# Sample-attention inputs loaded once for all eight sequences, with the outputs gathered in the query buffer and stored once

A Trainium2 kernel in raw Bass, reviewed for correctness before it was run.

## The reference

~~~python
import math
import jax, jax.numpy as jnp
from jax import lax
import numpy as np
D_MODEL = 2048
BATCH = 1
SEQ = 512
DEPTH = 1
DEC_BATCH = 8
DEC_SEQ = 8
PAST_LEN = 2048
PAGE_SIZE = 128
ATT_HEADS = 16
ATT_HEAD_DIM = 64
D_ATT = ATT_HEADS * ATT_HEAD_DIM
Q_BLOCK = 128
D_SSM = D_MODEL
SSM_HEAD_DIM = 64
SSM_HEADS = D_SSM // SSM_HEAD_DIM
SSM_GROUPS = 8
SSM_STATE = 128
CONV_WIDTH = 4
CONV_DIM = D_SSM + 2 * SSM_GROUPS * SSM_STATE
SSD_CHUNK = 128
PEER_HEADS = 8
N_KEYS = 128
N_EXPERTS = N_KEYS * N_KEYS
PK_DIM = 256
PK_HALF = PK_DIM // 2
PK_TOPK = 16
PEER_BLOCK = 128
IN_SIZES = (D_ATT, D_ATT, D_ATT, ATT_HEADS, D_SSM, CONV_DIM, SSM_HEADS, D_MODEL, D_MODEL)
N_IN = 3 * D_ATT + ATT_HEADS + D_SSM + CONV_DIM + SSM_HEADS + 2 * D_MODEL
DEEPNORM_ALPHA = (2 * DEPTH) ** 0.25
DEEPNORM_BETA = (8 * DEPTH) ** -0.25
NORM_EPS = 1e-5
CACHE_FORGET_BIAS = 7.0
kernel_name = 'fox_mamba2_peer_hybrid_step'
def layer_norm(x, g, b):
    xf = x.astype(jnp.float32)
    mu = jnp.mean(xf, -1, keepdims=True)
    var = jnp.mean(jnp.square(xf - mu), -1, keepdims=True)
    return ((xf - mu) * lax.rsqrt(var + NORM_EPS)).astype(x.dtype) * g + b
def split_in(u):
    offs, acc = [], 0
    for s in IN_SIZES[:-1]:
        acc += s
        offs.append(acc)
    return jnp.split(u, offs, axis=-1)
def mixer_inputs(x, w_in, b_fgate):
    bsz, l = x.shape[:2]
    q, k, v, fg, z, xbc, dt_raw, ga, gs = split_in(x @ w_in)
    shp = (bsz, l, ATT_HEADS, ATT_HEAD_DIM)
    logf = jax.nn.log_sigmoid(fg.astype(jnp.float32) + b_fgate)
    return q.reshape(shp), k.reshape(shp), v.reshape(shp), logf, z, xbc, dt_raw, ga, gs
def fox_prompt(q, k, v, logf):
    b, s, h, dh = q.shape
    scale = dh ** -0.5
    cum_t = jnp.transpose(lax.cumsum(logf, axis=1), (0, 2, 1))
    kpos = jnp.arange(s)
    def block(i):
        start = i * Q_BLOCK
        qb = lax.dynamic_slice_in_dim(q, start, Q_BLOCK, axis=1)
        cq = lax.dynamic_slice_in_dim(cum_t, start, Q_BLOCK, axis=2)
        logits = jnp.einsum('bqhd,bkhd->bhqk', qb, k).astype(jnp.float32) * scale
        logits = logits + cq[..., :, None] - cum_t[..., None, :]
        qpos = start + jnp.arange(Q_BLOCK)
        logits = jnp.where(kpos[None, :] <= qpos[:, None], logits, -jnp.inf)
        p = jax.nn.softmax(logits, axis=-1).astype(v.dtype)
        return jnp.einsum('bhqk,bkhd->bqhd', p, v)
    out = lax.map(block, jnp.arange(s // Q_BLOCK))
    return jnp.moveaxis(out, 0, 1).reshape(b, s, h, dh)
def fox_sample(q, k, v, logf, k_past, v_past, logf_past):
    l = q.shape[1]
    past = k_past.shape[1]
    scale = q.shape[-1] ** -0.5
    lp32 = logf_past.astype(jnp.float32)
    rev = lax.cumsum(lp32, axis=1, reverse=True) - lp32
    rev_t = jnp.transpose(rev, (0, 2, 1))
    cn_t = jnp.transpose(lax.cumsum(logf, axis=1), (0, 2, 1))
    lg_past = jnp.einsum('bqhd,bkhd->bhqk', q, k_past).astype(jnp.float32) * scale
    lg_past = lg_past + cn_t[..., :, None] + rev_t[..., None, :]
    lg_new = jnp.einsum('bqhd,bkhd->bhqk', q, k).astype(jnp.float32) * scale
    lg_new = lg_new + cn_t[..., :, None] - cn_t[..., None, :]
    causal = jnp.tril(jnp.ones((l, l), dtype=bool))
    lg_new = jnp.where(causal, lg_new, -jnp.inf)
    p = jax.nn.softmax(jnp.concatenate([lg_past, lg_new], axis=-1), axis=-1).astype(v.dtype)
    return (jnp.einsum('bhqk,bkhd->bqhd', p[..., :past], v_past)
            + jnp.einsum('bhqk,bkhd->bqhd', p[..., past:], v))
def causal_conv(xbc, buf, w, b):
    l = xbc.shape[1]
    xp = jnp.concatenate([buf.astype(xbc.dtype), xbc], axis=1)
    y = b
    for j in range(CONV_WIDTH):
        y = y + w[j] * xp[:, j:j + l]
    return jax.nn.silu(y), xp[:, l:]
def ssd(x, dt, a, bm, cm, h0):
    bsz, l = x.shape[:2]
    t = math.gcd(SSD_CHUNK, l)
    nc = l // t
    r = SSM_HEADS // SSM_GROUPS
    xc = (x * dt[..., None]).reshape(bsz, nc, t, SSM_GROUPS, r, SSM_HEAD_DIM)
    cs = lax.cumsum((dt * a).reshape(bsz, nc, t, SSM_GROUPS, r), axis=2)
    bc = bm.reshape(bsz, nc, t, SSM_GROUPS, SSM_STATE)
    cc = cm.reshape(bsz, nc, t, SSM_GROUPS, SSM_STATE)
    seg = cs[:, :, :, None] - cs[:, :, None, :]
    causal = jnp.tril(jnp.ones((t, t), dtype=bool))[:, :, None, None]
    decay = jnp.where(causal, jnp.exp(jnp.where(causal, seg, 0.0)), 0.0)
    cb = jnp.einsum('bctgn,bcsgn->bctsg', cc, bc)
    y_diag = jnp.einsum('bctsg,bctsgr,bcsgrp->bctgrp', cb, decay, xc)
    decay_end = jnp.exp(cs[:, :, -1:] - cs)
    states = jnp.einsum('bcsgn,bcsgr,bcsgrp->bcgrpn', bc, decay_end, xc)
    chunk_decay = jnp.exp(cs[:, :, -1])
    def step(h, inp):
        st, dec = inp
        return h * dec[..., None, None] + st, h
    h0g = h0.reshape(bsz, SSM_GROUPS, r, SSM_HEAD_DIM, SSM_STATE)
    h_fin, h_prev = lax.scan(step, h0g, (jnp.moveaxis(states, 1, 0), jnp.moveaxis(chunk_decay, 1, 0)))
    h_prev = jnp.moveaxis(h_prev, 0, 1)
    y_off = jnp.einsum('bctgn,bcgrpn,bctgr->bctgrp', cc, h_prev, jnp.exp(cs))
    y = (y_diag + y_off).reshape(bsz, l, SSM_HEADS, SSM_HEAD_DIM)
    return y, h_fin.reshape(bsz, SSM_HEADS, SSM_HEAD_DIM, SSM_STATE)
def mamba_branch(z, xbc, dt_raw, conv_buf, h0, conv_w, conv_b, dt_bias, a_log, d_skip, norm_w):
    bsz, l = z.shape[:2]
    xbc, new_buf = causal_conv(xbc, conv_buf, conv_w, conv_b)
    xs, bm, cm = jnp.split(xbc, [D_SSM, D_SSM + SSM_GROUPS * SSM_STATE], axis=-1)
    xs = xs.reshape(bsz, l, SSM_HEADS, SSM_HEAD_DIM)
    dt = jax.nn.softplus(dt_raw.astype(jnp.float32) + dt_bias)
    a = -jnp.exp(a_log.astype(jnp.float32))
    y, h_new = ssd(xs, dt, a, bm.reshape(bsz, l, SSM_GROUPS, SSM_STATE),
                   cm.reshape(bsz, l, SSM_GROUPS, SSM_STATE), h0.astype(jnp.float32))
    y = (y + d_skip[:, None] * xs).reshape(bsz, l, D_SSM) * jax.nn.silu(z)
    yg = y.reshape(bsz, l, SSM_GROUPS, D_SSM // SSM_GROUPS).astype(jnp.float32)
    yg = yg * lax.rsqrt(jnp.mean(jnp.square(yg), -1, keepdims=True) + NORM_EPS)
    return yg.reshape(bsz, l, D_SSM).astype(z.dtype) * norm_w, new_buf, h_new
def merge_branches(x, att, ssm, ga, gs, w_br_att, w_br_ssm, w_out, g, b):
    bsz, l = x.shape[:2]
    mixed = (jax.nn.sigmoid(ga) * (att.reshape(bsz, l, D_ATT) @ w_br_att)
             + jax.nn.sigmoid(gs) * (ssm @ w_br_ssm))
    return layer_norm(DEEPNORM_ALPHA * x + mixed @ w_out, g, b)
def peer(x, w_query, sub_keys, expert_u, expert_v):
    shp = x.shape
    xt = x.reshape(-1, D_MODEL)
    n = xt.shape[0]
    n_pad = -(-n // PEER_BLOCK) * PEER_BLOCK
    xt = jnp.pad(xt, ((0, n_pad - n), (0, 0)))
    def block(xb):
        tn = xb.shape[0]
        q = (xb @ w_query).reshape(tn, PEER_HEADS, 2, PK_HALF)
        s = jnp.einsum('thkd,hknd->thkn', q, sub_keys).astype(jnp.float32)
        top_s, top_i = lax.top_k(s, PK_TOPK)
        cand_s = (top_s[:, :, 0, :, None] + top_s[:, :, 1, None, :]).reshape(tn, PEER_HEADS, PK_TOPK * PK_TOPK)
        cand_i = (top_i[:, :, 0, :, None] * N_KEYS + top_i[:, :, 1, None, :]).reshape(tn, PEER_HEADS, PK_TOPK * PK_TOPK)
        best_s, best_j = lax.top_k(cand_s, PK_TOPK)
        experts = jnp.take_along_axis(cand_i, best_j, axis=-1)
        gates = jax.nn.softmax(best_s, axis=-1).astype(xb.dtype)
        act = jax.nn.gelu(jnp.einsum('thkd,td->thk', expert_u[experts], xb), approximate=False)
        return jnp.einsum('thk,thkd->td', gates * act, expert_v[experts])
    out = lax.map(block, xt.reshape(-1, PEER_BLOCK, D_MODEL))
    return out.reshape(n_pad, D_MODEL)[:n].reshape(shp)
def setup_inputs(seed: int = 0) -> dict:
    key = jax.random.key(seed)
    ks = jax.random.split(key, 32)
    f32 = jnp.float32
    n_pages = PAST_LEN // PAGE_SIZE
    n_pool = (5 * DEC_BATCH * n_pages + 3) // 4
    def nrm(k, shape, s=1.0):
        return s * jax.random.normal(k, shape, f32)
    x_prompt = nrm(ks[0], (BATCH, SEQ, D_MODEL))
    x_sample = nrm(ks[1], (DEC_BATCH, DEC_SEQ, D_MODEL))
    cache_k = nrm(ks[2], (DEPTH, n_pool, PAGE_SIZE, ATT_HEADS, ATT_HEAD_DIM))
    cache_v = nrm(ks[3], (DEPTH, n_pool, PAGE_SIZE, ATT_HEADS, ATT_HEAD_DIM))
    cache_logf = jax.nn.log_sigmoid(CACHE_FORGET_BIAS + nrm(ks[4], (DEPTH, n_pool, PAGE_SIZE, ATT_HEADS), 0.5))
    state_ssm = nrm(ks[5], (DEPTH, DEC_BATCH, SSM_HEADS, SSM_HEAD_DIM, SSM_STATE), 0.1)
    state_conv = nrm(ks[6], (DEPTH, DEC_BATCH, CONV_WIDTH - 1, CONV_DIM))
    page_table = jax.random.permutation(ks[7], n_pool)[: DEC_BATCH * n_pages].reshape(DEC_BATCH, n_pages).astype(jnp.int32)
    w_in = nrm(ks[8], (DEPTH, D_MODEL, N_IN), D_MODEL ** -0.5)
    b_fgate = jax.random.uniform(ks[9], (DEPTH, ATT_HEADS), f32, 1.0, 4.0)
    conv_w = nrm(ks[10], (DEPTH, CONV_WIDTH, CONV_DIM), CONV_WIDTH ** -0.5)
    conv_b = nrm(ks[11], (DEPTH, CONV_DIM), 0.01)
    dt0 = jnp.exp(jax.random.uniform(ks[12], (DEPTH, SSM_HEADS), f32, math.log(1e-3), math.log(1e-1)))
    dt_bias = dt0 + jnp.log(-jnp.expm1(-dt0))
    a_log = jnp.log(jax.random.uniform(ks[13], (DEPTH, SSM_HEADS), f32, 1.0, 16.0))
    d_skip = 1.0 + nrm(ks[14], (DEPTH, SSM_HEADS), 0.1)
    ssm_norm_w = 1.0 + nrm(ks[15], (DEPTH, D_SSM), 0.1)
    w_br_att = nrm(ks[16], (DEPTH, D_ATT, D_MODEL), D_ATT ** -0.5)
    w_br_ssm = nrm(ks[17], (DEPTH, D_SSM, D_MODEL), D_SSM ** -0.5)
    w_out = nrm(ks[18], (DEPTH, D_MODEL, D_MODEL), DEEPNORM_BETA * D_MODEL ** -0.5)
    ln1_g = 1.0 + nrm(ks[19], (DEPTH, D_MODEL), 0.1)
    ln1_b = nrm(ks[20], (DEPTH, D_MODEL), 0.01)
    w_query = nrm(ks[21], (DEPTH, D_MODEL, PEER_HEADS * PK_DIM), D_MODEL ** -0.5)
    sub_keys = nrm(ks[22], (DEPTH, PEER_HEADS, 2, N_KEYS, PK_HALF), PK_HALF ** -0.5)
    expert_u = nrm(ks[23], (DEPTH, N_EXPERTS, D_MODEL), D_MODEL ** -0.5)
    expert_v = nrm(ks[24], (DEPTH, N_EXPERTS, D_MODEL), DEEPNORM_BETA)
    ln2_g = 1.0 + nrm(ks[25], (DEPTH, D_MODEL), 0.1)
    ln2_b = nrm(ks[26], (DEPTH, D_MODEL), 0.01)
    return {'x_prompt': x_prompt, 'x_sample': x_sample, 'cache_k': cache_k, 'cache_v': cache_v,
            'cache_logf': cache_logf, 'state_ssm': state_ssm, 'state_conv': state_conv,
            'page_table': page_table, 'w_in': w_in, 'b_fgate': b_fgate, 'conv_w': conv_w,
            'conv_b': conv_b, 'dt_bias': dt_bias, 'a_log': a_log, 'd_skip': d_skip,
            'ssm_norm_w': ssm_norm_w, 'w_br_att': w_br_att, 'w_br_ssm': w_br_ssm, 'w_out': w_out,
            'ln1_g': ln1_g, 'ln1_b': ln1_b, 'w_query': w_query, 'sub_keys': sub_keys,
            'expert_u': expert_u, 'expert_v': expert_v, 'ln2_g': ln2_g, 'ln2_b': ln2_b}
def reference(x_prompt, x_sample, cache_k, cache_v, cache_logf, state_ssm, state_conv, page_table,
              w_in, b_fgate, conv_w, conv_b, dt_bias, a_log, d_skip, ssm_norm_w,
              w_br_att, w_br_ssm, w_out, ln1_g, ln1_b, w_query, sub_keys, expert_u, expert_v,
              ln2_g, ln2_b):
    n_seq = x_prompt.shape[0]
    dec_b = x_sample.shape[0]
    xp, xs = x_prompt, x_sample
    kp_l, vp_l, fp_l, hp_l, cp_l = [], [], [], [], []
    ks_l, vs_l, fs_l, hs_l, cs_l = [], [], [], [], []
    for i in range(DEPTH):
        ssm_w = (conv_w[i], conv_b[i], dt_bias[i], a_log[i], d_skip[i], ssm_norm_w[i])
        merge_w = (w_br_att[i], w_br_ssm[i], w_out[i], ln1_g[i], ln1_b[i])
        peer_w = (w_query[i], sub_keys[i], expert_u[i], expert_v[i])
        q, k, v, logf, z, xbc, dt_raw, ga, gs = mixer_inputs(xp, w_in[i], b_fgate[i])
        att = fox_prompt(q, k, v, logf)
        buf0 = jnp.zeros((n_seq, CONV_WIDTH - 1, CONV_DIM), xp.dtype)
        h0 = jnp.zeros((n_seq, SSM_HEADS, SSM_HEAD_DIM, SSM_STATE), jnp.float32)
        ssm, conv_new, h_new = mamba_branch(z, xbc, dt_raw, buf0, h0, *ssm_w)
        xp = merge_branches(xp, att, ssm, ga, gs, *merge_w)
        xp = layer_norm(DEEPNORM_ALPHA * xp + peer(xp, *peer_w), ln2_g[i], ln2_b[i])
        kp_l.append(k); vp_l.append(v); fp_l.append(logf); hp_l.append(h_new); cp_l.append(conv_new)
        q, k, v, logf, z, xbc, dt_raw, ga, gs = mixer_inputs(xs, w_in[i], b_fgate[i])
        k_past = cache_k[i][page_table].reshape(dec_b, -1, ATT_HEADS, ATT_HEAD_DIM)
        v_past = cache_v[i][page_table].reshape(dec_b, -1, ATT_HEADS, ATT_HEAD_DIM)
        f_past = cache_logf[i][page_table].reshape(dec_b, -1, ATT_HEADS)
        att = fox_sample(q, k, v, logf, k_past, v_past, f_past)
        ssm, conv_new, h_new = mamba_branch(z, xbc, dt_raw, state_conv[i], state_ssm[i], *ssm_w)
        xs = merge_branches(xs, att, ssm, ga, gs, *merge_w)
        xs = layer_norm(DEEPNORM_ALPHA * xs + peer(xs, *peer_w), ln2_g[i], ln2_b[i])
        ks_l.append(k); vs_l.append(v); fs_l.append(logf); hs_l.append(h_new); cs_l.append(conv_new)
    k_prompt = jnp.stack(kp_l)
    v_prompt = jnp.stack(vp_l)
    logf_prompt = jnp.stack(fp_l)
    ssm_prompt = jnp.stack(hp_l)
    conv_prompt = jnp.stack(cp_l)
    k_sample = jnp.stack(ks_l)
    v_sample = jnp.stack(vs_l)
    logf_sample = jnp.stack(fs_l)
    ssm_sample = jnp.stack(hs_l)
    conv_sample = jnp.stack(cs_l)
    return (xp, xs, k_prompt, v_prompt, logf_prompt, ssm_prompt, conv_prompt,
            k_sample, v_sample, logf_sample, ssm_sample, conv_sample)
_drawn_inputs = setup_inputs
def setup_inputs(seed=0):
    import zlib
    import numpy as np
    out = dict(_drawn_inputs(seed))
    spreads = {}
    factors = {'cache_logf': 165.627, 'conv_b': 3.328, 'ln2_b': 5.813}
    for name, (base, spread) in spreads.items():
        noise = np.random.default_rng([zlib.crc32(name.encode()), seed]).standard_normal(out[name].shape)
        drawn = base * np.exp(spread * noise) if base else spread * noise
        out[name] = __import__('jax').numpy.asarray(drawn.astype(out[name].dtype))
    for name, factor in factors.items():
        out[name] = (out[name] * factor).astype(out[name].dtype)
    return out
~~~

## The kernel before

This version passed the check below.

Parts that the change does not touch are left out, as marked.

~~~python
from contextlib import ExitStack
import concourse.bass as bass
from concourse import mybir
F32 = mybir.dt.float32
F32R = mybir.dt.float32r
I32 = mybir.dt.int32
U32 = mybir.dt.uint32
ALU = mybir.AluOpType
ACT = mybir.ActivationFunctionType
AX = mybir.AxisListType.X
ds = bass.ds
P = 128
D = 2048
KT = D // P
TP, NB, TB = 512, 8, 8
TS = NB * TB
T = TP + TS
HALF = T // 2
AH, DH = 16, 64
DA = AH * DH
SH, SG, SR, SN = 32, 8, 4, 128
PAGES, PAGE = 16, 128
PH, NK, TOPK = 8, 128, 16
PICKS = PH * TOPK
ALPHA = 2.0 ** 0.25
EPS = 1e-5
NEG = -1e30
LOW = -3.0e38
MISC, Q0, K0, X0, B0, C0, Z0, GA0, GS0 = 0, 1, 9, 17, 33, 41, 49, 65, 81
NT = 97
TT = [(i * P, min(P, T - i * P)) for i in range(5)]
class Tools:
# ... lines 33 to 35 left out
    def pool_sem(self, name):
        return self.whole.enter_context(self.nc.semaphore(name))
    def sem(self, name):
        self.sems.append(self.ctx.enter_context(self.nc.semaphore(name)))
# ... lines 40 to 55 left out
    def hold(self, eng, name):
        if name not in self.held:
            self.held[name] = self.sem("held_" + name)
        eng.sem_inc(self.held[name], 1)
def diagonal(ap, rows, width, blocks, start, size):
    v = ap.rearrange("p (j c) -> p j c", c=width + 2 * size)
    return v[rows[0]:rows[1], 0:blocks, start:start + size]
class Early:
    def __init__(self, nc, tl, ctx):
        sb = lambda n, s, d=F32: ctx.enter_context(nc.sbuf_tensor(n, s, d))
# ... lines 66 to 76 left out
def project_and_prompt(nc, tl, io, dr, early):
    RING = 4
    VB = KT // 4
    V_ITEMS = 2 * VB
    FIRST = 17
    SLOTS = 20
    STEPS = 16
    QB = TP // P
    KA = DH + 2
    ROUNDS = (NT - FIRST) // SLOTS
    VT = [(t0 if n == P else T - P, P - n) for t0, n in TT]
    item_of = lambda tau: tau if tau == 0 else tau + V_ITEMS
    step_of = lambda t: None if t % 5 == 4 else 4 * (t // 5) + t % 5
    CONV = [t for t in range(SLOTS) if t % 5 in (1, 3)]
    PLAIN = [t for t in range(SLOTS) if t % 5 not in (1, 3)]
    tile_of = lambda r, t: X0 + 8 * r + CONV.index(t) if t in CONV else Z0 + 12 * r + PLAIN.index(t)
    with ExitStack() as ctx:
        sb = lambda n, s, d=F32: ctx.enter_context(nc.sbuf_tensor(n, s, d))
# ... lines 95 to 101 left out
        acc = ctx.enter_context(nc.psum_tensor("a_acc", [P, 8, 512], F32))
# ... lines 103 to 117 left out
        with ExitStack() as c:
            m = c.enter_context(nc.sbuf_tensor("b_m", [64, T], F32))
        o = sb("d_o", [DH, 2, TP])
        with ExitStack() as c:
            pg = c.enter_context(nc.sbuf_tensor("e_pg", [P, NB * PAGES], I32))
            lane = c.enter_context(nc.sbuf_tensor("e_lane", [P, NB * PAGES], I32))
            pf = c.enter_context(nc.sbuf_tensor("e_pf", [P, PAGES], I32))
# ... lines 125 to 191 left out
        with nc.Block() as block:
            @block.sync
            def _(sp):
# ... lines 195 to 215 left out
                for k in range(2):
                    sp.dma_start(qa[DH + 1:DH + 2, k, :], io["ones_row"][:, 0:TP]).then_inc(d_const, 16)
                    sp.dma_start(ka[DH:DH + 1, k, :], io["ones_row"][:, 0:TP]).then_inc(d_const, 16)
                for i in range(3, V_ITEMS):
                    load_v(i)
# ... lines 221 to 243 left out
            def _(pe):
# ... lines 245 to 276 left out
                def scores(r, s):
# ... lines 278 to 281 left out
                    if type(r) is not int or s >= 2:
                        pe.wait_ge(e_out, STEPS * r + s - 1)
                    nc.tensor.matmul(p_s[:, s % 2, 0:n], qa[:, k % 2, b * P:n], ka[:, k % 2, 0:n], start=True, stop=True).then_inc(s_out, 1)
                def turn(r, s):
                    b = s % QB
# ... lines 287 to 330 left out
            def _(act):
# ... lines 332 to 358 left out
                def gates(tau):
# ... lines 360 to 370 left out
                    if tau == 6:
                        act.wait_ge(rest_out, 1)
                        nc.scalar.activation(wf[32:64, :], wf[32:64, :], ACT.Exp).then_inc(g_decay, 1)
                        act.wait_ge(cums_out, 1)
                        act.dma_start(dr["logfT"], l[0:AH, :]).then_inc(g_stored, 16)
                        act.dma_start(dr["cum"], cum[0:AH, :]).then_inc(g_stored, 16)
                        act.dma_start(dr["ncum"], ncum).then_inc(g_stored, 16)
                        act.dma_start(dr["cs"], cum[32:64, :]).then_inc(g_stored, 16)
                    if tau == 11:
# ... lines 380 to 382 left out
                def load_head(h, k, r):
                    act.dma_start(qraw[:, k % 2, :], uh[ds(h + 2 * Q0, 1), :, 0:TP].rearrange("a p n -> (a p) n")).then_inc(loaded[k % 2], 16)
                    act.dma_start(ka[0:DH, k % 2, :], uh[ds(h + 2 * K0, 1), :, 0:TP].rearrange("a p n -> (a p) n")).then_inc(loaded[k % 2], 16)
                    act.dma_start(qa[DH:DH + 1, k % 2, :], dr["cum"][ds(h, 1), 0:TP]).then_inc(loaded[k % 2], 16)
                    act.dma_start(ka[DH + 1:KA, k % 2, :], dr["ncum"][ds(h, 1), 0:TP]).then_inc(loaded[k % 2], 16)
                    act.dma_start(vv[:, k % 2, :, :], dr["v_heads"][ds(h, 1), 0:TP, :].rearrange("a (c p) d -> p (a c) d", p=P)
                                  ).then_inc(loaded[k % 2], 16)
# ... lines 390 to 406 left out
                back = lambda r, s, n: (r, s - n) if s >= n else (r - 1, s - n + STEPS)
                def body(r, t, last=False):
                    s = step_of(t)
                    if s is not None and (type(r) is not int or r > 0 or s >= 1):
# ... lines 411 to 454 left out
            def _(dve):
# ... lines 456 to 521 left out
                def scale(h, k, r):
                    dve.wait_ge(loaded[k % 2], 160 * r + 80 * (k // 2) + 80)
                    v.tensor_scalar(qa[0:DH, k % 2, :], qraw[:, k % 2, :], DH ** -0.5, None, ALU.mult).then_inc(q_out, 1)
                def maximum(r, s):
                    n = (s % QB + 1) * P
# ... lines 527 to 540 left out
                def output(h, k):
                    dve.wait_ge(pv_out, QB * h + QB)
                    if type(h) is not int or h >= 2:
                        dve.wait_ge(o_stored, h - 1)
                    v.tensor_copy(o[:, k % 2, :], p_o[0:DH, :]).then_inc(o_out, 1)
                def conv(r, t):
                    c = CONV.index(t)
# ... lines 548 to 570 left out
                back = lambda r, s, n: (r, s - n) if s >= n else (r - 1, s - n + STEPS)
                def body(r, t, last=False):
                    s = step_of(t)
                    first = type(r) is int and r == 0
# ... lines 575 to 631 left out
            def _(pool):
                def store(tau, r=0):
# ... lines 634 to 642 left out
                    if late:
                        tl.hold(pool, "a_pool")
                        pool.dma_start(dr["uT"][ds(tile_of(r, tau - FIRST), 1)].rearrange("a p n -> (a p) n"), out[:, tau % RING, :]).then_inc(flight, 16)
                        pool.wait_ge(flight, 16 * 12 * r + 16 * (FIRST + 8 + PLAIN.index(tau - FIRST) + 1))
                    else:
                        pool.dma_start(dr["uT"][tau], out[:, tau % RING, :]).then_inc(flight, 16)
                        if K0 <= tau < K0 + 8:
                            pool.dma_start(dr["kT_out"][tau - K0], out[:, tau % RING, :]).then_inc(flight, 16)
                        pool.wait_ge(flight, 16 * (tau + 1) + 16 * min(max(tau - K0 + 1, 0), 8))
                    pool.sem_inc(stored[tau % RING], 16)
                def store_head(h, k):
# ... lines 654 to 689 left out
def mamba_and_samples(nc, tl, io, dr, early):
    FACN = 5 * 3 * SR
    GC = 4
    RK, RV = 6, 8
    HQ = AH * TB
    QS, VS = HQ // 4, DA // 4
    NLOAD = 16 * (1 + 4 + 1)
    CH = [(i * P, P) for i in range(4)] + [(TP, TS)]
    with ExitStack() as ctx:
        sb = lambda n, s, d=F32: ctx.enter_context(nc.sbuf_tensor(n, s, d))
        pb = lambda n, s: ctx.enter_context(nc.psum_tensor(n, s, F32))
# ... lines 701 to 714 left out
        mm = sb("c_mm", [P, SR, P])
        cd = sb("c_cd", [P, 2, SR, 4 + NB])
        hT = sb("c_hT", [P, 2, 2 * P])
        y = sb("c_y", [P, 2, T])
        t2 = sb("c_t2", [P, 2, P])
        mo = sb("c_mo", [P, 2, T])
        ms = sb("c_ms", [P, T])
        p_tok = pb("c_p_tok", [P, 512])
        p_cb = pb("c_p_cb", [P, 512])
        p_yo = pb("c_p_yo", [P, 2, 2, P])
        p_s = pb("c_p_s", [P, 512])
        p_y, p_o = p_yo[:, 0, :, :], p_yo[:, 1, :, :]
        q = sb("e_q", [P, 2, 8, TB])
        kn = sb("e_kn", [P, 2, 8, TB])
        vn = sb("e_vn", [TB, DA])
        ncn = sb("e_ncn", [AH, 2, TB])
        rev = sb("e_rev", [P, PAGES * PAGE])
        one = sb("e_one", [P, 1])
        qp = sb("e_qp", [P, 8 * (P + 2 * TB)])
        kr = sb("e_kr", [P, RK, DA])
        vr = sb("e_vr", [P, RV, DA])
        pr = sb("e_pr", [P, 4, 512])
        prn = sb("e_prn", [P, TB])
        sn = sb("e_sn", [P, TB])
        st = sb("e_st", [P, 16])
        pT = sb("e_pT", [P, PAGES, P])
        pnT = sb("e_pnT", [TB, P])
        ov = sb("e_ov", [P, VS])
        oT = sb("e_oT", [P, 8, TB])
        sel = sb("e_sel", [P, NB, HQ])
        e_ps = pb("e_ps", [P, 4, 512])
        const_in = tl.sem("c_const_in")
        loaded = [tl.sem(f"c_loaded{k}") for k in range(2)]
        gc_in = tl.sem("c_gc_in")
        xc_in = [tl.sem(f"c_xc_in{k}") for k in range(2)]
        exp_out = tl.sem("c_exp_out")
        z_out = tl.sem("c_z_out")
        tok_out = tl.sem("c_tok_out")
        tok_free = tl.sem("c_tok_free")
        b_out = tl.sem("c_b_out")
        seg_out = tl.sem("c_seg_out")
# ... lines 756 to 758 left out
        h_out = tl.sem("c_h_out")
        bm_out = tl.sem("c_bm_out")
        u_out = tl.sem("c_u_out")
        u_free = tl.sem("c_u_free")
        sq_out = tl.sem("c_sq_out")
        n_out = tl.sem("c_n_out")
        n_free = tl.sem("c_n_free")
        root_out = tl.sem("c_root_out")
        group_done = tl.sem("c_group_done")
        m_st = tl.sem("c_m_st")
        h_st = tl.sem("c_h_st")
        s_st = tl.sem("c_s_st")
        q_in = [tl.sem(f"e_q_in{k}") for k in range(2)]
        v_new_in = tl.sem("e_v_new_in")
        k_in = [tl.pool_sem(f"e_k_in{s}") for s in range(RK)]
        v_in = [tl.pool_sem(f"e_v_in{s}") for s in range(RV)]
        q_out = tl.sem("e_q_out")
        rev_out = tl.sem("e_rev_out")
        k_used = tl.sem("e_k_used")
        v_used = tl.sem("e_v_used")
        new_out = tl.sem("e_new_out")
        sn_out = tl.sem("e_sn_out")
        s_out = tl.sem("e_s_out")
        max_out = tl.sem("e_max_out")
        e_out = tl.sem("e_e_out")
# ... lines 784 to 790 left out
        x_out = tl.sem("e_x_out")
        d_out = tl.sem("e_d_out")
        att_st = tl.sem("e_att_st")
        with nc.Block() as block:
            @block.sync
            def _(sp):
                def load_xc(g):
                    k = g % 2
                    sp.dma_start(xc2[:, k, 0:2, :], dr["xcT"][2 * g:2 * g + 2].rearrange("a p n -> p a n")).then_inc(xc_in[k], 16)
                    for j, t0 in ((2, B0 - X0), (3, C0 - X0)):
                        sp.dma_start(xc2[:, k, j, :], dr["xcT"][t0 + g]).then_inc(xc_in[k], 16)
                def load_sums(g):
                    for i in range(SR):
                        row = dr["cs"][SR * g + i:SR * g + i + 1, :]
                        sp.dma_start(csb[:, g % 2, i, :], row.to_broadcast([P, T])).then_inc(loaded[g % 2], 16)
                def load_group(g):
                    k = g % 2
                    sp.dma_start(z[:, k, :, :], dr["uT"][Z0 + 2 * g:Z0 + 2 * g + 2].rearrange("a p n -> p a n")).then_inc(loaded[k], 16)
                    if g >= 2:
                        sp.wait_ge(s_st, 16 * (g - 1))
                    sp.dma_start(h0[:, k, :, :], io["ssm_old"][g]).then_inc(loaded[k], 16)
                def load_new(b):
                    t0 = TP + TB * b
                    sp.dma_start(q[:, b % 2, :, :], dr["uT"][Q0:Q0 + 8, :, t0:t0 + TB].rearrange("a p n -> p a n")).then_inc(q_in[b % 2], 16)
                    sp.dma_start(kn[:, b % 2, :, :], dr["uT"][K0:K0 + 8, :, t0:t0 + TB].rearrange("a p n -> p a n")).then_inc(q_in[b % 2], 16)
                    sp.dma_start(ncn[:, b % 2, :], dr["ncum"][:, t0:t0 + TB]).then_inc(q_in[b % 2], 16)
                def load_v(b):
                    t0 = TP + TB * b
                    sp.dma_start(vn[:, :], dr["v_tok"][t0:t0 + TB, :]).then_inc(v_new_in, 16)
                load_xc(0)
                sp.dma_start(gc[:, :, :], io["group_par"].rearrange("g p n -> p g n")).then_inc(gc_in, 16)
                load_new(0)
                sp.dma_start(sel[:, :, :], io["sel_hq"]).then_inc(const_in, 16)
                sp.dma_start(tf[:, :, :], dr["facg"].rearrange("g p n -> p g n")).then_inc(const_in, 16)
                load_sums(0)
                load_group(0)
                load_v(0)
                load_new(1)
                load_sums(1)
                load_group(1)
                load_xc(1)
                for g in range(8):
                    k = g % 2
                    sp.wait_ge(u_free, 4 * g + 4)
                    sp.dma_start(dr["ssm_pT"][g], hT[:, k, :]).then_inc(h_st, 16)
                    sp.dma_start(dr["ssm_sT"][g], h0[:, k, :, :]).then_inc(s_st, 16)
                    if g < 6:
                        load_sums(g + 2)
                    if g < 6:
                        load_xc(g + 2)
                    sp.wait_ge(o_out, g + 1)
                    if g < 7:
                        load_v(g + 1)
                    if g < 6:
                        load_new(g + 2)
                    sp.wait_ge(d_out, g + 1)
                    sp.dma_start(dr["attT"][:, :, TP + TB * g:TP + TB * g + TB].rearrange("a p n -> p a n"), oT[:, :, :]).then_inc(att_st, 16)
                    sp.wait_ge(group_done, g + 1)
                    sp.dma_start(dr["mT"][2 * g:2 * g + 2].rearrange("a p n -> p a n"), mo[:, :, :]).then_inc(m_st, 16)
                    if g < 6:
                        load_group(g + 2)
                for s in (h_st, s_st, m_st, att_st):
                    sp.wait_ge(s, 128)
            @block.gpsimd
            def _(pool):
                tl.clear_last(pool)
                def page_k(b, c):
                    n = PAGES * b + c
                    if n >= RK:
                        pool.wait_ge(k_used, n - RK + 1)
                    pool.indirect_dma_start(kr[:, n % RK, :], None, io["cache_k"],
                                            bass.IndirectOffsetOnAxis(ik[:, n:n + 1], axis=0)).then_inc(k_in[n % RK], 16)
                def page_v(b, c):
                    n = PAGES * b + c
                    if n >= RV:
                        pool.wait_ge(v_used, n - RV + 1)
# ... lines 867 to 882 left out
            def _(dve):
# ... lines 884 to 916 left out
                def after_matrix(g, c):
# ... lines 918 to 929 left out
                    if c == 0:
                        if g >= 2:
                            dve.wait_ge(h_st, 16 * (g - 1))
                        v.tensor_copy(hT[:, k, :], p_s[:, 0:2 * P])
                    elif c < 4:
# ... lines 935 to 938 left out
                def sample_states(g, u):
# ... lines 940 to 942 left out
                    for b in (2 * u, 2 * u + 1):
                        for i in range(SR):
                            cols = slice(64 * i, 64 * i + 64)
                            v.scalar_tensor_tensor(h0[:, k, b, cols], h0[:, k, b, cols], cd[:, k, i, 4 + b:5 + b],
                                                   bank[:, (b % 2) * 256 + 64 * i:(b % 2) * 256 + 64 * i + 64], ALU.mult, ALU.add)
                    dve.drain().then_inc(u_free, 1)
                def gated(g):
# ... lines 950 to 953 left out
                    if g:
                        dve.wait_ge(m_st, 16 * g)
                    v.tensor_tensor(mo[:, :, :], zz, zz, ALU.mult).then_inc(sq_out, 1)
                def mean_square(g):
                    dve.wait_ge(n_out, g + 1)
                    for bank, lo, h in ((p_cb, P, 0), (p_s, 0, 1)):
                        last = v.tensor_scalar(ms[:, h * HALF:(h + 1) * HALF], bank[:, lo:lo + HALF], 1.0 / (2 * P), EPS, ALU.mult, ALU.add)
                    last.then_inc(n_free, 1)
                def normed(g):
                    dve.wait_ge(root_out, g + 1)
                    v.reciprocal(ms[:, :], ms[:, :])
                    dve.drain()
                    for j in range(2):
                        v.scalar_tensor_tensor(mo[:, j, :], z[:, g % 2, j, :], gc[:, g, 2 + j:3 + j], ms[:, :], ALU.mult, ALU.mult)
                    dve.drain().then_inc(group_done, 1)
                def query(b):
                    dve.wait_ge(q_in[b % 2], 48 * (b // 2) + 48)
                    if b:
                        dve.wait_ge(s_out, 4 * b)
                    v.tensor_scalar(diagonal(qp, (0, DH), P, 8, 0, TB), q[0:DH, b % 2, :, :], DH ** -0.5, None, ALU.mult)
                    v.tensor_scalar(diagonal(qp, (DH, P), P, 8, TB, TB), q[DH:P, b % 2, :, :], DH ** -0.5, None, ALU.mult)
                    dve.drain().then_inc(q_out, 1)
                def forget_sums():
                    dve.wait_ge(lf_in, 16 * PAGES)
                    v.tensor_tensor_scan(rev[:, :], one[:, :].to_broadcast([P, PAGES * PAGE]), lf[:, :], 0.0, ALU.mult, ALU.add)
                    dve.drain()
                    v.tensor_tensor(rev[:, :], rev[:, :], lf[:, :], ALU.subtract).then_inc(rev_out, 1)
                def new_scores(b):
                    dve.wait_ge(new_out, b + 1)
                    v.tensor_tensor(sn[:, :], e_ps[:, 0, 0:TB], maskn[:, :], ALU.add)
                    dve.drain().then_inc(sn_out, 1)
                def maximum(b):
                    dve.wait_ge(s_out, 4 * b + 3)
                    v.reduce_max(st[:, 0:1], sn[:, :], AX)
                    v.reduce_max(st[:, 1:2], e_ps[:, 0:3, :].rearrange("p a n -> p (a n)"), AX)
                    dve.wait_ge(s_out, 4 * b + 4)
                    v.reduce_max(st[:, 2:3], e_ps[:, 3, :], AX)
                    dve.drain()
                    v.reduce_max(st[:, 3:4], st[:, 0:3], AX)
                    dve.drain()
                    v.tensor_scalar(st[:, 4:5], st[:, 3:4], -1.0, None, ALU.mult).then_inc(max_out, 1)
                def total(b):
                    dve.wait_ge(e_out, 5 * b + 5)
                    v.tensor_reduce(st[:, 10:11], st[:, 5:10], AX, ALU.add)
                    dve.drain()
                    v.reciprocal(st[:, 11:12], st[:, 10:11]).then_inc(l_out, 1)
                def outputs(b):
                    dve.wait_ge(x_out, b + 1)
                    if b:
                        dve.wait_ge(att_st, 16 * b)
                    for i in range(2):
                        tv = e_ps[:, 2, i * P:(i + 1) * P].rearrange("p (s c) -> p s c", c=QS)
                        for lo, off in ((0, 0), (DH, TB)):
                            at = 2 * TB * i + off
                            v.tensor_copy(oT[lo:lo + DH, i::2, :], tv[lo:lo + DH, :, at:at + TB])
                    dve.drain().then_inc(d_out, 1)
                v.memset(xpad[:, :, :], 0.0)
                v.memset(qp[:, :], 0.0)
                v.memset(one[:, :], 1.0)
                dve.drain()
                query(0)
                forget_sums()
                dve.wait_ge(early.loaded, 80)
                dve.wait_ge(const_in, 32)
                dve.wait_ge(gc_in, 16)
                for g in range(8):
                    new_scores(g)
# ... lines 1021 to 1057 left out
            def _(act):
# ... lines 1059 to 1076 left out
                for g in range(8):
# ... lines 1078 to 1080 left out
                    for u in range(4):
                        nc.scalar.activation(pr[:, u, :], e_ps[:, u, :], ACT.Exp, bias=st[:, 4:5], accum_out=st[:, 5 + u:6 + u]).then_inc(e_out, 1)
                    nc.scalar.activation(prn[:, :], sn[:, :], ACT.Exp, bias=st[:, 4:5], accum_out=st[:, 9:10]).then_inc(e_out, 1)
                    for u in range(4):
                        act.wait_ge(t_out, 4 * g + u + 1)
                        nc.scalar.copy(pT[:, 4 * u:4 * u + 4, :], e_ps[:, u, :].rearrange("p (c q) -> p c q", q=P)).then_inc(tc_out, 1)
                        if u == 1:
                            decay(g, 4)
                    act.wait_ge(tn_out, g + 1)
                    nc.scalar.copy(pnT[:, :], e_ps[0:TB, 3, 0:P]).then_inc(tnc_out, 1)
                    if g < 7:
                        gate(g + 1)
                    act.wait_ge(l_out, g + 1)
                    act.wait_ge(o_out, g + 1)
                    nc.scalar.mul(ov[:, :], e_ps[:, 0, 0:VS], st[:, 11:12]).then_inc(oc_out, 1)
                    if g < 7:
                        decays(g + 1)
# ... lines 1098 to 1100 left out
            def _(pe):
# ... lines 1102 to 1139 left out
                def sample_states(g, u):
# ... lines 1141 to 1147 left out
                    for b in (2 * u, 2 * u + 1):
                        last = nc.tensor.matmul(bank[:, (b % 2) * 256:(b % 2) * 256 + 256], bmask[0:TS, b, :], xst[0:TS, :],
                                                start=True, stop=True)
                    last.then_inc(u_out, 1)
                def square_sums(g):
                    pe.wait_ge(sq_out, g + 1)
                    pe.wait_ge(u_free, 4 * g + 4)
                    for bank, lo, h in ((p_cb, P, 0), (p_s, 0, 1)):
                        for j in range(2):
                            last = nc.tensor.matmul(bank[:, lo:lo + HALF], ones[:, :], mo[:, j, h * HALF:(h + 1) * HALF],
                                                    start=(j == 0), stop=(j == 1))
                    last.then_inc(n_out, 1)
                def new_scores(b):
                    pe.wait_ge(q_out, b + 1)
                    if b:
                        pe.wait_ge(oc_out, b)
                    for j in range(8):
                        nc.tensor.matmul(e_ps[:, 0, 0:TB], qp[:, j * P:(j + 1) * P], kn[:, b % 2, j, :], start=(j == 0), stop=False)
                    nc.tensor.matmul(e_ps[:, 0, 0:TB], sel[0:AH, 0, :], ncn[:, b % 2, :], start=False, stop=True).then_inc(new_out, 1)
                def scores(b, u):
                    if u == 0:
                        pe.wait_ge(sn_out, b + 1)
                        pe.wait_ge(rev_out, 1)
                    if u == 2 and b:
                        pe.wait_ge(d_out, b)
                    bank = e_ps[:, u, :]
                    for c in range(4 * u, 4 * u + 4):
                        m = PAGES * b + c
                        pe.wait_ge(k_in[m % RK], 16 * (m // RK) + 16)
                        for i in range(2):
                            for s in range(4):
                                j = 2 * s + i
                                rows = slice(QS * s, QS * s + QS)
                                last = nc.tensor.matmul(bank[rows, (c % 4) * PAGE:(c % 4 + 1) * PAGE],
                                                        qp[:, j * P + QS * s:j * P + QS * s + QS], kr[:, m % RK, j * P:(j + 1) * P],
                                                        start=(i == 0 and c % 4 == 0), stop=False, skip_group_check=True)
                        last.then_inc(k_used, 1)
                    nc.tensor.matmul(bank, sel[:, b, :], rev[:, 512 * u:512 * u + 512], start=False, stop=True,
                                     skip_group_check=True).then_inc(s_out, 1)
                def turn(b, u):
                    pe.wait_ge(e_out, 5 * b + u + 1)
                    for c in range(4):
                        last = nc.tensor.transpose(e_ps[:, u, c * P:(c + 1) * P], pr[:, u, c * PAGE:(c + 1) * PAGE], ident[:, :])
                    last.then_inc(t_out, 1)
                def turn_new(b):
                    pe.wait_ge(e_out, 5 * b + 5)
                    pe.wait_ge(tc_out, 4 * b + 4)
                    nc.tensor.transpose(e_ps[0:TB, 3, 0:P], prn[:, :], ident[:, :]).then_inc(tn_out, 1)
                def values(b, u):
                    pe.wait_ge(tc_out, 4 * b + max(2, u + 1))
                    for c in range(4 * u, 4 * u + 4):
                        m = PAGES * b + c
                        pe.wait_ge(v_in[m % RV], 16 * (m // RV) + 16)
                        for s in range(4):
                            rows = slice(QS * s, QS * s + QS)
                            last = nc.tensor.matmul(e_ps[rows, 0, 0:VS], pT[:, c, rows], vr[:, m % RV, VS * s:VS * s + VS],
                                                    start=(c == 0), stop=False, skip_group_check=True)
                        last.then_inc(v_used, 1)
                def values_new(b):
                    pe.wait_ge(tnc_out, b + 1)
                    pe.wait_ge(v_new_in, 16 * b + 16)
                    for s in range(4):
                        rows = slice(QS * s, QS * s + QS)
                        last = nc.tensor.matmul(e_ps[rows, 0, 0:VS], pnT[:, rows], vn[:, VS * s:VS * s + VS],
                                                start=False, stop=True, skip_group_check=True)
                    last.then_inc(o_out, 1)
                def turn_out(b):
                    pe.wait_ge(oc_out, b + 1)
                    for i in range(2):
                        last = nc.tensor.transpose(e_ps[:, 2, i * P:(i + 1) * P], ov[:, i * P:(i + 1) * P], ident[:, :])
                    last.then_inc(x_out, 1)
                pe.wait_ge(early.loaded, 80)
                pe.wait_ge(const_in, 32)
                pe.wait_ge(q_in[0], 48)
                new_scores(0)
                for g in range(8):
                    tokens(g, 0)
                    scores(g, 0)
                    for c in range(3):
                        products(g, c)
                        tokens(g, c + 1)
                        scores(g, c + 1)
                    products(g, 3)
                    tokens(g, 4)
                    for u in range(4):
                        turn(g, u)
# ... lines 1234 to 1248 left out
def front(nc, tl, io, dr):
    NTL = D // P
    KA = DA // P
    W = KT * P
    RW = 3
    M1, M2, O1, Q1 = 0, NTL // 2, NTL // 2 + NTL, NTL // 2 + 3 * NTL
    ITEMS = Q1 + 2 * NTL
    GROUPS = ((0, 1), (2, 3, 4))
    COLS = ((0, 2 * P), (2 * P, T))
    NX1 = COLS[1][1] - COLS[1][0]
    with ExitStack() as ctx:
        place = lambda c, n, s, d=F32: c.enter_context(nc.sbuf_tensor(n, s, d))
# ... lines 1261 to 1286 left out
        acc = ctx.enter_context(nc.psum_tensor("f_acc", [P, 8, 512], F32))
# ... lines 1288 to 1328 left out
        TURN_AT = {i: [i - (O1 + 20)] for i in range(O1 + 20, O1 + 28)}
        TURN_AT.update({Q1 + 7 + u: [8 + 2 * u, 9 + 2 * u] for u in range(6)})
        with nc.Block() as block:
            @block.sync
            def _(sp):
# ... lines 1334 to 1348 left out
                def load_gate(s):
                    if s >= 4:
                        sp.wait_ge(mixed, s - 3)
                    sp.dma_start(gate[:, s % 4, :], dr["uT"][(GA0 if s < NTL else GS0) + s % NTL]).then_inc(gate_in[s % 4], 16)
                def load_xa(q):
                    sp.dma_start(xa[:, 2 * q:2 * q + 2, :], dr["attT"][2 * q:2 * q + 2].rearrange("a p n -> p a n")).then_inc(xa_in[q], 16)
                load_xa(0)
                load_item(0)
# ... lines 1357 to 1377 left out
            def _(pe):
                def three(acc_of, parts, k, first_k, last_k):
                    for t, (stationary, moving) in enumerate(parts):
                        last = nc.tensor.matmul(acc_of, stationary, moving, start=(k == first_k and t == 0), stop=(k == last_k and t == 2))
                    return last
                def merge(step, i, half, ks, hi, lo):
                    if step >= 4:
                        pe.wait_ge(mixed, step - 3)
# ... lines 1386 to 1459 left out
            def _(act):
# ... lines 1461 to 1508 left out
                def copy_query(m):
                    lo, hi = COLS[m // NTL]
                    act.wait_ge(item_done, Q1 + m + 1)
                    if m >= 4:
                        act.wait_ge(q_stored[m % 4], 16 * (m // 4))
                    nc.scalar.copy(qo[:, m % 4, 0:hi - lo], acc[:, m % 4, 0:hi - lo]).then_inc(q_out, 1)
                split_xa(0)
                split(0)
# ... lines 1517 to 1683 left out
            def _(pool):
# ... lines 1685 to 1694 left out
                def store_query(m):
                    lo, hi = COLS[m // NTL]
                    pool.wait_ge(q_out, m + 1)
                    pool.dma_start(dr["qT"][m % NTL, :, lo:hi], qo[:, m % 4, 0:hi - lo]).then_inc(q_stored[m % 4], 16)
                pool.wait_ge(item_done, O1)
                for j in range(5):
# ... lines 1701 to 1719 left out
def peer(nc, tl, io, dr):
    S = 2 * PH
    R = 8
    UN = 16
    ORDER = (0, 4, 1, 2, 3)
    FIN = (0, 4, 3, 1, 2)
    DENSE = (1, 2)
    LATE = 3
    SLOT = {0: 0, 4: 1, LATE: 2}
    ND = 3 * P
    NV = 2 * P
    RV = 4
    NG = NK * NK // (2 * P)
    HP = PICKS // 2
    NE = NK * NK // P
    RU = 6
    SCORES_AT = {1: 1, 2: 3, 3: 6, 4: 11}
    GATE_AT = {0: 1, 1: 3, 2: 5, 3: 8, 4: 14}
    ROUTE_AT = {0: 1, 8: 2, 17: 3, 33: 4}
    GATES_AT = {6: 0, 8: 1, 15: 2, 24: 3, 43: 4}
    SUMS_AT = {16: 0, 25: 1}
    with ExitStack() as ctx:
        sb = lambda n, s, d=F32: ctx.enter_context(nc.sbuf_tensor(n, s, d))
        def over(*named):
            with ExitStack() as c:
                return [c.enter_context(nc.sbuf_tensor(n, sh, d)) for n, sh, d in named]
# ... lines 1746 to 1775 left out
        ps = ctx.enter_context(nc.psum_tensor("i_ps", [P, 8, 512], F32))
# ... lines 1777 to 1833 left out
        with nc.Block() as block:
            @block.sync
            def _(sp):
# ... lines 1837 to 1851 left out
                def keys(p):
                    j, n = ORDER[p], rows_of(ORDER[p])
                    sp.wait_ge(scored, 2 * p)
                    sp.dma_start(qt[:, :, 0:n], dr["qT"][:, :, j * P:j * P + n].rearrange("k p n -> p k n")).then_inc(q_in, 16)
                def gate_tiles(n):
                    if n >= 2:
# ... lines 1858 to 1866 left out
                def store_y(j):
                    n, p = rows_of(j), done[j]
                    sp.wait_ge(normed, p + 1)
                    sp.dma_start(dr["y"][j * P:j * P + n, :], rest[j][0:n, :]).then_inc(y_out, 16)
                def tiles(lo, hi):
                    for e in range(max(8 * lo, RU), 8 * hi):
                        if e == NE - 6:
# ... lines 1874 to 1882 left out
                for half in range(2):
                    sp.dma_start(x1[half * TS:half * TS + TS, 1, :], dr["x1"][TP:T, :]).then_inc(x1_in[1], 16)
                tiles(0, SCORES_AT[1] + 1)
                keys(2)
# ... lines 1887 to 1898 left out
                sp.wait_ge(hi_out, 1)
                sp.dma_start(qt[0:TS, :, :].rearrange("p a b -> p (a b)"), x1[TS:P, 1, :]).then_inc(hi_in, 16)
                for m in range(4):
                    sp.wait_ge(h_stored[m], 16 * (NE // 4))
# ... lines 1903 to 1923 left out
            def _(pe):
                pe.sem_inc(e_done, 4)
                def scores(p):
                    n = rows_of(ORDER[p])
                    if p:
                        pe.wait_ge(q_in, 16 * p)
                    for half in range(2):
                        if p == 0:
# ... lines 1932 to 1936 left out
                        last.then_inc(scored, 1)
                def dense(lo, hi):
                    for e in range(8 * lo, 8 * hi):
                        pe.wait_ge(h_out, e + 1)
# ... lines 1941 to 2077 left out
            def _(dve):
                v = nc.vector
                dve.sem_inc(row_used, R)
                def top16(n, src, lo, hi, vals, idx):
                    for i in range(lo, hi):
                        v.max(vals[0:n, i, 0:8], src(i))
# ... lines 2084 to 2191 left out
                def finish(j):
# ... lines 2193 to 2204 left out
                    if j == 4:
                        v.tensor_copy(x1[TS:P, 1, :], acc[TS:P, :]).then_inc(hi_out, 1)
                        dve.drain()
                    else:
                        mean(j)
                def join_halves():
                    rr = x1[0:TS, 1, :]
                    dve.wait_ge(hi_in, 16)
                    v.scalar_tensor_tensor(rr, rr, 1.0, qt[0:TS, :, :].rearrange("p a b -> p (a b)"), ALU.mult, ALU.add,
                                           accum_out=st[0:TS, 4, 0:1]).then_inc(joined, 1)
                    mean(4)
                def variance(j):
# ... lines 2217 to 2321 left out
            def _(pool):
# ... lines 2323 to 2346 left out
                pool.wait_ge(gates_out, 2)
                pool.dma_start(ei[TS:P, 4, 0:HP], ei[0:TS, 4, HP:PICKS]).then_inc(moved, 16)
                pool.dma_start(gt[TS:P, 4, 0:HP], gt[0:TS, 4, HP:PICKS]).then_inc(moved, 16)
                pool.wait_ge(moved, 32)
                for k in range(HP):
# ... lines 2352 to 2371 left out
OUTS = {"y": (T, D), "kT_out": (8, P, T), "v_tok": (T, DA), "logfT": (AH, T), "ssm_pT": (SG, P, 2 * P),
        "ssm_sT": (SG, P, NB, 2 * P), "convT": (32, P, 27)}
SCRATCH = {"uT": (NT, P, T), "xcT": (32, P, T), "cum": (AH, T), "ncum": (AH, T), "cs": (SH, T), "facg": (SG, P, 60), "mT": (KT, P, T),
# ... lines 2375 to 2390 left out
def kernel(**inputs):
# ... lines 2392 to 2454 left out
    io = {n: nc.dram_tensor("in_" + n, w.shape, mb.dt.from_np(w.dtype), kind="ExternalInput").ap() for n, w in arrays.items()}
    dr = {n: nc.dram_tensor("out_" + n, s, F32, kind="ExternalOutput").ap() for n, s in OUTS.items()}
    dr.update({n: nc.dram_tensor("tmp_" + n, s, F32, kind="Internal").ap() for n, s in SCRATCH.items()})
# ... lines 2458 to 2472 left out
~~~

## The change

The stage used to fetch queries, new keys and negated forget sums per sample sequence into two-slot rings, and to store each sequence's attention output on its own. This version loads the 64 sample columns of all three with one DMA each before the loop, and every sequence slices its own eight columns. The transposed outputs go back into the columns of `q` that their sequence has finished with, so `oT` disappears and one DMA stores all of `attT[:, :, TP:T]` after the last sequence. The aim is fewer small DMAs and fewer waits between the sync queue and VectorE.

~~~diff
--- before.py
+++ after.py
@@ -723,12 +723,12 @@
         p_cb = pb("c_p_cb", [P, 512])
         p_yo = pb("c_p_yo", [P, 2, 2, P])
         p_s = pb("c_p_s", [P, 512])
         p_y, p_o = p_yo[:, 0, :, :], p_yo[:, 1, :, :]
-        q = sb("e_q", [P, 2, 8, TB])
-        kn = sb("e_kn", [P, 2, 8, TB])
+        q = sb("e_q", [P, 8, TS])
+        kn = sb("e_kn", [P, 8, TS])
         vn = sb("e_vn", [TB, DA])
-        ncn = sb("e_ncn", [AH, 2, TB])
+        ncn = sb("e_ncn", [AH, TS])
         rev = sb("e_rev", [P, PAGES * PAGE])
         one = sb("e_one", [P, 1])
         qp = sb("e_qp", [P, 8 * (P + 2 * TB)])
         kr = sb("e_kr", [P, RK, DA])
@@ -739,9 +739,8 @@
         st = sb("e_st", [P, 16])
         pT = sb("e_pT", [P, PAGES, P])
         pnT = sb("e_pnT", [TB, P])
         ov = sb("e_ov", [P, VS])
-        oT = sb("e_oT", [P, 8, TB])
         sel = sb("e_sel", [P, NB, HQ])
         e_ps = pb("e_ps", [P, 4, 512])
         const_in = tl.sem("c_const_in")
         loaded = [tl.sem(f"c_loaded{k}") for k in range(2)]
@@ -767,9 +766,9 @@
         group_done = tl.sem("c_group_done")
         m_st = tl.sem("c_m_st")
         h_st = tl.sem("c_h_st")
         s_st = tl.sem("c_s_st")
-        q_in = [tl.sem(f"e_q_in{k}") for k in range(2)]
+        q_in = tl.sem("e_q_in")
         v_new_in = tl.sem("e_v_new_in")
         k_in = [tl.pool_sem(f"e_k_in{s}") for s in range(RK)]
         v_in = [tl.pool_sem(f"e_v_in{s}") for s in range(RV)]
         q_out = tl.sem("e_q_out")
@@ -808,25 +807,23 @@
                     sp.dma_start(z[:, k, :, :], dr["uT"][Z0 + 2 * g:Z0 + 2 * g + 2].rearrange("a p n -> p a n")).then_inc(loaded[k], 16)
                     if g >= 2:
                         sp.wait_ge(s_st, 16 * (g - 1))
                     sp.dma_start(h0[:, k, :, :], io["ssm_old"][g]).then_inc(loaded[k], 16)
-                def load_new(b):
-                    t0 = TP + TB * b
-                    sp.dma_start(q[:, b % 2, :, :], dr["uT"][Q0:Q0 + 8, :, t0:t0 + TB].rearrange("a p n -> p a n")).then_inc(q_in[b % 2], 16)
-                    sp.dma_start(kn[:, b % 2, :, :], dr["uT"][K0:K0 + 8, :, t0:t0 + TB].rearrange("a p n -> p a n")).then_inc(q_in[b % 2], 16)
-                    sp.dma_start(ncn[:, b % 2, :], dr["ncum"][:, t0:t0 + TB]).then_inc(q_in[b % 2], 16)
+                def load_new():
+                    sp.dma_start(q[:, :, :], dr["uT"][Q0:Q0 + 8, :, TP:T].rearrange("a p n -> p a n")).then_inc(q_in, 16)
+                    sp.dma_start(kn[:, :, :], dr["uT"][K0:K0 + 8, :, TP:T].rearrange("a p n -> p a n")).then_inc(q_in, 16)
+                    sp.dma_start(ncn[:, :], dr["ncum"][:, TP:T]).then_inc(q_in, 16)
                 def load_v(b):
                     t0 = TP + TB * b
                     sp.dma_start(vn[:, :], dr["v_tok"][t0:t0 + TB, :]).then_inc(v_new_in, 16)
                 load_xc(0)
                 sp.dma_start(gc[:, :, :], io["group_par"].rearrange("g p n -> p g n")).then_inc(gc_in, 16)
-                load_new(0)
+                load_new()
                 sp.dma_start(sel[:, :, :], io["sel_hq"]).then_inc(const_in, 16)
                 sp.dma_start(tf[:, :, :], dr["facg"].rearrange("g p n -> p g n")).then_inc(const_in, 16)
                 load_sums(0)
                 load_group(0)
                 load_v(0)
-                load_new(1)
                 load_sums(1)
                 load_group(1)
                 load_xc(1)
                 for g in range(8):
@@ -840,18 +837,18 @@
                         load_xc(g + 2)
                     sp.wait_ge(o_out, g + 1)
                     if g < 7:
                         load_v(g + 1)
-                    if g < 6:
-                        load_new(g + 2)
-                    sp.wait_ge(d_out, g + 1)
-                    sp.dma_start(dr["attT"][:, :, TP + TB * g:TP + TB * g + TB].rearrange("a p n -> p a n"), oT[:, :, :]).then_inc(att_st, 16)
                     sp.wait_ge(group_done, g + 1)
                     sp.dma_start(dr["mT"][2 * g:2 * g + 2].rearrange("a p n -> p a n"), mo[:, :, :]).then_inc(m_st, 16)
                     if g < 6:
                         load_group(g + 2)
-                for s in (h_st, s_st, m_st, att_st):
+                    if g == 7:
+                        sp.wait_ge(d_out, 8)
+                        sp.dma_start(dr["attT"][:, :, TP:T].rearrange("a p n -> p a n"), q[:, :, :]).then_inc(att_st, 16)
+                for s in (h_st, s_st, m_st):
                     sp.wait_ge(s, 128)
+                sp.wait_ge(att_st, 16)
             @block.gpsimd
             def _(pool):
                 tl.clear_last(pool)
                 def page_k(b, c):
@@ -966,13 +963,15 @@
                     for j in range(2):
                         v.scalar_tensor_tensor(mo[:, j, :], z[:, g % 2, j, :], gc[:, g, 2 + j:3 + j], ms[:, :], ALU.mult, ALU.mult)
                     dve.drain().then_inc(group_done, 1)
                 def query(b):
-                    dve.wait_ge(q_in[b % 2], 48 * (b // 2) + 48)
+                    new = slice(TB * b, TB * b + TB)
+                    if b == 0:
+                        dve.wait_ge(q_in, 48)
                     if b:
                         dve.wait_ge(s_out, 4 * b)
-                    v.tensor_scalar(diagonal(qp, (0, DH), P, 8, 0, TB), q[0:DH, b % 2, :, :], DH ** -0.5, None, ALU.mult)
-                    v.tensor_scalar(diagonal(qp, (DH, P), P, 8, TB, TB), q[DH:P, b % 2, :, :], DH ** -0.5, None, ALU.mult)
+                    v.tensor_scalar(diagonal(qp, (0, DH), P, 8, 0, TB), q[0:DH, :, new], DH ** -0.5, None, ALU.mult)
+                    v.tensor_scalar(diagonal(qp, (DH, P), P, 8, TB, TB), q[DH:P, :, new], DH ** -0.5, None, ALU.mult)
                     dve.drain().then_inc(q_out, 1)
                 def forget_sums():
                     dve.wait_ge(lf_in, 16 * PAGES)
                     v.tensor_tensor_scan(rev[:, :], one[:, :].to_broadcast([P, PAGES * PAGE]), lf[:, :], 0.0, ALU.mult, ALU.add)
@@ -998,15 +997,14 @@
                     dve.drain()
                     v.reciprocal(st[:, 11:12], st[:, 10:11]).then_inc(l_out, 1)
                 def outputs(b):
                     dve.wait_ge(x_out, b + 1)
-                    if b:
-                        dve.wait_ge(att_st, 16 * b)
+                    new = slice(TB * b, TB * b + TB)
                     for i in range(2):
                         tv = e_ps[:, 2, i * P:(i + 1) * P].rearrange("p (s c) -> p s c", c=QS)
                         for lo, off in ((0, 0), (DH, TB)):
                             at = 2 * TB * i + off
-                            v.tensor_copy(oT[lo:lo + DH, i::2, :], tv[lo:lo + DH, :, at:at + TB])
+                            v.tensor_copy(q[lo:lo + DH, i::2, new], tv[lo:lo + DH, :, at:at + TB])
                     dve.drain().then_inc(d_out, 1)
                 v.memset(xpad[:, :, :], 0.0)
                 v.memset(qp[:, :], 0.0)
                 v.memset(one[:, :], 1.0)
@@ -1160,11 +1158,12 @@
                 def new_scores(b):
                     pe.wait_ge(q_out, b + 1)
                     if b:
                         pe.wait_ge(oc_out, b)
+                    new = slice(TB * b, TB * b + TB)
                     for j in range(8):
-                        nc.tensor.matmul(e_ps[:, 0, 0:TB], qp[:, j * P:(j + 1) * P], kn[:, b % 2, j, :], start=(j == 0), stop=False)
-                    nc.tensor.matmul(e_ps[:, 0, 0:TB], sel[0:AH, 0, :], ncn[:, b % 2, :], start=False, stop=True).then_inc(new_out, 1)
+                        nc.tensor.matmul(e_ps[:, 0, 0:TB], qp[:, j * P:(j + 1) * P], kn[:, j, new], start=(j == 0), stop=False)
+                    nc.tensor.matmul(e_ps[:, 0, 0:TB], sel[0:AH, 0, :], ncn[:, new], start=False, stop=True).then_inc(new_out, 1)
                 def scores(b, u):
                     if u == 0:
                         pe.wait_ge(sn_out, b + 1)
                         pe.wait_ge(rev_out, 1)
@@ -1217,9 +1216,9 @@
                         last = nc.tensor.transpose(e_ps[:, 2, i * P:(i + 1) * P], ov[:, i * P:(i + 1) * P], ident[:, :])
                     last.then_inc(x_out, 1)
                 pe.wait_ge(early.loaded, 80)
                 pe.wait_ge(const_in, 32)
-                pe.wait_ge(q_in[0], 48)
+                pe.wait_ge(q_in, 48)
                 new_scores(0)
                 for g in range(8):
                     tokens(g, 0)
                     scores(g, 0)
~~~

## The check

The check is the build for the chip, then a run in the instruction-level simulator with its race detector on. The run must end, and the outputs must be finite and agree with the reference within bounds. The ways it can end:

A. it passes
B. a data race: two accesses to the same memory (SBUF, PSUM or DRAM) that nothing orders, a PSUM bank conflict among them
C. a semaphore race: a wait that different increments can meet, or an increment or clear that is not ordered with a wait and can change what the wait sees
D. deadlock or hang: instructions wait on each other for ever, whether the build finds the cycle, the simulator stops, or the run times out
E. NaN or inf turns up in an output or on the way
F. wrong values: finite, but they differ from the reference by more than the check allows
G. a read of memory that was never written or still holds another tile's data, or an access out of bounds
H. the build refuses the kernel: no space, an operand or instruction that the hardware rules do not allow, or a check of the builder such as low-precision accumulation
I. the chip stops the program with an error

## The review, before the run

**`q`: two roles in one buffer.** This is the riskiest idea.
- The writers are the load DMA and `outputs(b)`. The readers are `query(b)` and the final store.
- Load before use: `query(0)` runs `dve.wait_ge(q_in, 48)`. Later queries and all `outputs` calls follow it on the same engine.
- `query(b)` reads columns 8b to 8b+7, and `outputs(b)` overwrites exactly those columns.
- `outputs(b)` waits for `x_out` at b+1. That needs the transposes of `ov`, hence the values, the softmax and the scores of b, which need `q_out` at b+1.
- `q_out` comes from the drain that ends `query(b)`, so the read is finished before the overwrite.
- `query(b+1)` may fall on either side of `outputs(b)`, because the columns are disjoint.
- PE reads the scaled copy `qp`, never `q`.

**Final store.** `sp.wait_ge(d_out, 8)` needs all eight `outputs` drains. `q[lo:lo+DH, i::2, new]` covers both partition halves, both parities of j and all 64 columns, so no raw query value survives into `attT`. The j = 2s+i mapping is the one `oT` had.

**`kn` and `ncn`.** Each is written once and never refilled. PE waits `pe.wait_ge(q_in, 48)` before `new_scores(0)`, which covers every later slice. Dropping the ring also drops its reuse hazard.

**Semaphore counts.**
- `q_in`: three DMAs of 16 make 48, and both waits ask for the full total, so no partial mixture of completions can satisfy them.
- `att_st`: one DMA of 16, and the end now waits for 16. The wait of `16 * b` in `outputs` is gone. Had it stayed, VectorE would hang at b = 1.
- `d_out`: eight increments. PE still waits for b in `scores`, and SP waits for 8 once.
- `h_st`, `s_st` and `m_st`: still eight stores each, 128.

**Orderings that the removed waits gave by accident.**
- SP no longer stops at `d_out` g+1 in each trip. `load_v` and `load_sums`/`load_xc` already stood before that wait, behind `o_out` and `u_free`.
- The `mo` store and `load_group(g + 2)` keep `group_done` at g+1. The refill of `h0` also keeps its `s_st` wait.
- VectorE's `att_st` wait protected only `oT`. The `mo` and `hT` reuses have their own `m_st` and `h_st` waits.

**Deadlock.** Waits are removed. The only placement that is new is `d_out` 8 after the last `mT` store. `outputs(7)` no longer depends on SP storing earlier outputs, and nothing in the loop waits on the last store.

**Shapes.**
- The load is [128, 8, 64] on both sides, and `ncum[:, TP:T]` is [16, 64] into [16, 64].
- `q[0:DH, :, new]` is [64, 8, 8], matching `diagonal`.
- `kn[:, j, new]` is [128, 8] and `ncn[:, new]` is [16, 8], both with a unit inner step.
- The output copies stay [64, 4, 8].

**Numerics and PSUM.** The operands, accumulation flags and banks are the same.

**SBUF space: the place that deserves least trust.**
- `q` and `kn` each grow from 512 to 2048 bytes per partition, `ncn` grows from 64 to 256, and `oT` gives back 256. The net is +3008 bytes.
- The visible buffers of this stage sum to about 118 KB per partition after the change. `kr` and `vr` take 57,344 of that.
- The declarations left out include `xc2`, `csb`, `z` and `h0`, about 62 KB from their uses. The smaller tables and the early buffers come on top.
- The Trainium skill's "SBUF — State Buffer" page gives roughly 208 KiB usable. An estimate near 200 KB leaves room, but the hidden declarations prevent a proof.
- Reusing `q` for the outputs instead of adding a third 2 KB buffer suggests that the budget was considered.

No ordering or index fault remains open; only capacity is unproved.

Chances: A 84%, B 3%, C 1%, D 2%, E 0.5%, F 2%, G 1%, H 6%, I 0.5%.
Forecast: A.

## The result

The version passed the check. It also gave the right result on a Trainium2 chip.

## Why

The pass rests on five places.

**Columns of `q` change role only after their read.**
- `query(b)` reads columns 8b to 8b+7 and ends with `dve.drain().then_inc(q_out, 1)`.
- `outputs(b)` overwrites the same columns after `dve.wait_ge(x_out, b + 1)`.
- Between the two stands the whole attention of sequence b. `new_scores(b)` waits for `q_out` at b+1. The scores, exponentials, values, `ov` and the transposes of `turn_out(b)`, which raise `x_out`, follow from it.
- The matmuls read the scaled copy `qp`, so no matmul operand lies in `q`.
- Other sequences use other columns. The place of `query(b+1)` relative to `outputs(b)` therefore does not matter for `q`.
- A slip in `new` inside `outputs` that stays within the 64 columns would have put outputs in the wrong columns. A slice far enough ahead could also have overwritten a query not yet read.

**The single store sees a complete buffer.**
- Each `outputs(b)` ends with `dve.drain().then_inc(d_out, 1)`, and SP runs `sp.wait_ge(d_out, 8)` before it stores `q[:, :, :]`.
- The copies into `q[lo:lo + DH, i::2, new]` cover both partition halves, both values of i and, over eight calls, all 64 columns. Every raw query value has been replaced by then.
- A wait for 7 would not by itself have covered the last eight columns; whether the `group_done` wait before it would still have ordered the store after `outputs(7)` depends on VectorE's order in lines left out (not run).

**The semaphore totals moved together.**
- `q_in` receives 3 × 16 = 48, and both VectorE and PE wait for 48. No smaller total is used, so it does not matter which of the three loads lands first.
- `att_st` receives 16 once, and the closing wait is now `sp.wait_ge(att_st, 16)`.
- The old `dve.wait_ge(att_st, 16 * b)` in `outputs` is gone. Had it stayed, VectorE in `outputs(1)` would stand before its second `d_out` increment. It would wait for a store that SP issues only behind `d_out` 8, so neither could go on (not run).
- Leaving `att_st` in the closing loop, which waits for 128, would have hung SP after the only store (not run).

**In the printed lines, what the dropped waits guarded is gone or keeps another wait.**
- VectorE's `att_st` wait protected `oT`, which no longer exists.
- SP's wait for `d_out` in each trip preceded the store from `oT`.
- The `vn` refill still stands behind `o_out`. The `mo` store still stands behind `group_done`, and VectorE's next write to `mo` still stands behind `m_st`. The `hT` and `h0` reuses keep `h_st` and `s_st`.
- PE still runs `pe.wait_ge(d_out, b)` before it writes bank 2 for sequence b, so the bank that `outputs(b-1)` reads is not overwritten early.
- `kn` and `ncn` are written once, so the hazard of refilling a ring slot disappears.

**Space and numbers.**
- `q` and `kn` grow by 1536 bytes each per partition and `ncn` by 192, while `oT` returns 256. The net is 3008 bytes.
- The build accepted this, so it fits.
- The operands of each matmul and copy have the same shapes and values as before, so the results agree with the reference.

The evidence does not settle how much SBUF was left over, since several declarations are left out. It does not show whether any dropped wait had also ordered something else indirectly through the omitted lines. The pass with the race detector on says only that nothing was found unordered in that run. No timing is shown, so any gain in speed is open.

## On a chip

A simulator pass leaves open whether real DMA completion and VectorE timing respect the same orders; the reported chip run gave the right result, so no failure of those orders showed in its outputs. The DMA page of the Trainium skill says that an intermediate count of a shared semaphore does not tell which bytes have landed, and the code waits for the full 48 from three DMAs.

## The review in hindsight

The forecast was right. The deciding step was the chain for `q`: "That needs the transposes of `ov`, hence the values, the softmax and the scores of b, which need `q_out` at b+1." It turned the suspicious double use of one buffer into an order fixed by semaphores, and the note on disjoint columns closed the case of neighbouring sequences.

The counts for `q_in`, `att_st` and `d_out` were worked out with numbers. The review also named the stale wait that would have hung VectorE at b = 1.

One flaw is real, though small. On space it said that reusing `q` "suggests that the budget was considered". That is no evidence about bytes. The growth of 3008 bytes and the sum of the buffers were the argument, and the review rightly left capacity as its largest remaining doubt.

## What to carry to other kernels

When a buffer takes a second role, follow the semaphores from the last read of each slice in the old role to its first write in the new one, and check that the slices of different trips are disjoint. When many stores or loads become one, recount every wait on their semaphore, in the loop and at the end, because a leftover per-trip wait can hang. For each wait that is dropped, name what it protected and find the line that still protects any buffer that remains.
